# A change to a kernel

A Trainium2 kernel in raw Bass. Each change is traced through the code before it is run; then its result is given, and at the end why.

## The inputs

From the reference program:

~~~python
D_MODEL = 1024
BATCH = 1
SEQ = 256
DEPTH = 2
DEC_BATCH = 8
DEC_SEQ = 8
PAST_LEN = 2048
PAGE_SIZE = 128
D_MIX = 2 * D_MODEL
HG_WIDTH = D_MIX // 2
HG_KDIM = 128
HG_HEADS = HG_WIDTH // HG_KDIM
HG_VDIM = HG_WIDTH // HG_HEADS
HG_CHUNK = 32
LB_FLOOR = 1e-30
M_DINNER = D_MIX - HG_WIDTH
M_HEADDIM = 64
M_HEADS = M_DINNER // M_HEADDIM
M_DSTATE = 128
M_GROUPS = 2
CONV_W = 4
CONV_DIM = M_DINNER + 2 * M_GROUPS * M_DSTATE
M_CHUNK = 64
DT_MIN = 0.001
DT_MAX = 0.1
D_FF = 2816
EPS = 1e-6
PROJ_SIZES = (HG_HEADS * HG_KDIM, HG_HEADS * HG_KDIM, HG_HEADS * HG_VDIM, HG_HEADS * HG_VDIM, M_DINNER, CONV_DIM, M_HEADS)
D_PROJ = sum(PROJ_SIZES)
PROJ_SPLITS = tuple(int(s) for s in np.cumsum(PROJ_SIZES)[:-1])
kernel_name = "hymba_hgrn2_mamba2_macaron_step"
_drawn_inputs = setup_inputs
def setup_inputs(seed: int = 0) -> dict:
    key = jax.random.key(seed)
    ks = jax.random.split(key, 24)
    f32 = jnp.float32
    def nrm(k, shape, fan):
        return jax.random.normal(k, shape, f32) * (fan ** -0.5)
    def gauss(k, shape, s=1.0):
        return jax.random.normal(k, shape, f32) * s
    dt = jnp.exp(jax.random.uniform(ks[9], (DEPTH, M_HEADS), f32) * (math.log(DT_MAX) - math.log(DT_MIN)) + math.log(DT_MIN))
    return {
        "x_prompt": gauss(ks[0], (BATCH, SEQ, D_MODEL)),
        "x_sample": gauss(ks[1], (DEC_BATCH, DEC_SEQ, D_MODEL)),
        "state_hgrn": gauss(ks[2], (DEPTH, DEC_BATCH, HG_HEADS, HG_KDIM, HG_VDIM), 0.5),
        "state_ssm": gauss(ks[3], (DEPTH, DEC_BATCH, M_HEADS, M_HEADDIM, M_DSTATE), 0.5),
        "state_conv": gauss(ks[4], (DEPTH, DEC_BATCH, CONV_W - 1, CONV_DIM)),
        "w_in": nrm(ks[5], (DEPTH, D_MODEL, D_PROJ), D_MODEL),
        "hg_lb_logits": gauss(ks[6], (DEPTH, HG_HEADS * HG_KDIM)),
        "conv_w": nrm(ks[7], (DEPTH, CONV_W, CONV_DIM), CONV_W),
        "conv_b": gauss(ks[8], (DEPTH, CONV_DIM), 0.02),
        "dt_bias": dt + jnp.log(-jnp.expm1(-dt)),
        "a_log": jnp.log(jax.random.uniform(ks[10], (DEPTH, M_HEADS), f32, minval=1.0, maxval=16.0)),
        "d_skip": 1.0 + gauss(ks[11], (DEPTH, M_HEADS), 0.1),
        "hg_norm_w": 1.0 + gauss(ks[12], (DEPTH, HG_WIDTH), 0.05),
        "ssm_norm_w": 1.0 + gauss(ks[13], (DEPTH, M_DINNER), 0.05),
        "w_out": nrm(ks[14], (DEPTH, D_MIX, D_MODEL), D_MIX),
        "ffn1_w_gate": nrm(ks[15], (DEPTH, D_MODEL, D_FF), D_MODEL),
        "ffn1_w_up": nrm(ks[16], (DEPTH, D_MODEL, D_FF), D_MODEL),
        "ffn1_w_down": nrm(ks[17], (DEPTH, D_FF, D_MODEL), D_FF),
        "ffn2_w_gate": nrm(ks[18], (DEPTH, D_MODEL, D_FF), D_MODEL),
        "ffn2_w_up": nrm(ks[19], (DEPTH, D_MODEL, D_FF), D_MODEL),
        "ffn2_w_down": nrm(ks[20], (DEPTH, D_FF, D_MODEL), D_FF),
        "norm_gain": 1.0 + gauss(ks[21], (DEPTH, 6, D_MODEL), 0.05),
    }
def setup_inputs(seed=0):
    import zlib
    import numpy as np
    out = dict(_drawn_inputs(seed))
    spreads = {}
    factors = {}
    for name, (base, spread) in spreads.items():
        noise = np.random.default_rng([zlib.crc32(name.encode()), seed]).standard_normal(out[name].shape)
        drawn = base * np.exp(spread * noise) if base else spread * noise
        out[name] = __import__('jax').numpy.asarray(drawn.astype(out[name].dtype))
    for name, factor in factors.items():
        out[name] = (out[name] * factor).astype(out[name].dtype)
    return out
~~~

## The kernel

This version passes the check below. Parts that the changes do not touch are left out, as marked.

~~~python
from contextlib import ExitStack
import concourse.bass as bass
from concourse import mybir
F32 = mybir.dt.float32
F32R = mybir.dt.float32r
I32 = mybir.dt.int32
U8 = mybir.dt.uint8
ACT = mybir.ActivationFunctionType
ALU = mybir.AluOpType
ds = bass.ds
P = 128
LAYERS = 2
D = 1024
DT_ = D // P
SEQ = 256
NB, SL = 8, 8
NS = NB * SL
T = SEQ + NS
FF = 2816
FT = FF // P
KD = 128
HH_ = 8
HG = 4
MH, HD = 16, 64
PAIRS = MH // 2
CT = 12
# ... lines 27 to 55 left out
TILES = ((0, 128), (128, 128), (256, 64))
TURNS = (0, 2, 1)
# ... lines 58 to 63 left out
    def __init__(self, ctx, nc, name, per_layer, before=0):
        self.sem = ctx.enter_context(nc.semaphore(name))
        self.per_layer, self.before = per_layer, before
    def after(self, l, n):
        return l * self.per_layer + (n + self.before)
# ... lines 69 to 71 left out
def build(nc, a, o, ctx):
    base = (nc.sbuf_base + 31) // 32 * 32
    top = nc.sbuf_usable_end
    def place(name, shape, dtype, at):
        size = 4 if dtype in (F32, F32R, I32) else 1
        n = size
        for s in shape[1:]:
            n *= s
        assert at + n <= top, (name, at + n, top)
        return nc.alloc_sbuf_tensor_at(name, shape, dtype, offset=at), (at + n + 31) // 32 * 32
# ... lines 82 to 94 left out
    IDENT, at = place("IDENT", [P, P], F32, at)
# ... lines 96 to 121 left out
    XROW, e = place("XROW", [P, 3, D], F32, arena)
# ... lines 123 to 132 left out
    IBK, e = place("IBK", [NS, NB], I32, e)
    FB, e = place("FB", [NS, 2, NB], F32, e)
# ... lines 135 to 158 left out
    QM, _ = place("QM", [P, 2, HG, P], F32, e)
    VF0, e = place("VF0", [P, HG, T], F32, e)
# ... lines 161 to 167 stand in the diff
    VM, e = place("VM", [NS, NB // 2, KD], F32, e)
    YT, e = place("YT", [P, 2, KD], F32, e)
# ... lines 170 to 174 left out
    APC, e1 = place("APC", [P, 3, HG, 32], F32, e1)
# ... lines 176 to 186 left out
    XC, e = place("XC", [P, CT, T], F32, e)
    Z, _ = place("Z", [P, PAIRS, T], F32, at_hl + 8 * T * 4)
    at_dtx = e
    DTX, e = place("DTX", [P, 3, MH * HD], F32, e)
    BTOK, ebt = place("BTOK", [P, 3, 2 * P], F32, e)
# ... lines 192 to 196 left out
    SIN2, e6 = place("SIN2", [P, NB, KD], F32, at_acc)
    WXB, e6 = place("WXB", [P, MH * HD], F32, e6)
    assert e6 <= at_acc + 2 * 4 * XBW * 4
# ... lines 200 to 204 left out
    BMK, eco = place("BMK", [NS, NB // 2, P], F32, eco)
    assert eco <= at_hh + tail
    WX, e3 = place("WX", [P, 3, MH * HD], F32, at_xb)
# ... lines 208 to 214 stand in the diff
    YX, e4 = place("YX", [P, 2, 2, HD], F32, at_xh)
    SP, e4 = place("SP", [P, 2, P], F32, e4)
# ... lines 217 to 219 left out
    SQS, _ = place("SQS", [P, PAIRS, T], F32, at_xb)
    PS = ctx.enter_context(nc.psum_tensor("PS", [P, 8, 512], F32))
# ... lines 222 to 225 left out
    def sig(name, per_layer=0, before=0):
        return Signal(ctx, nc, name, per_layer, before)
    consts_done = sig("consts_done")
    iota_done = sig("iota_done")
# ... lines 230 to 236 stand in the diff
    lb_exp = sig("lb_exp")
    const_step = sig("const_step")
# ... lines 239 to 262 left out
    fk_ready = sig("fk_ready", 2 * 8)
    q_ready = sig("q_ready", 1 + 2)
# ... lines 265 to 277 stand in the diff
    ktok_ready = sig("ktok_ready", 2 * 3)
    sp1_ready = sig("sp1_ready", 2)
# ... lines 280 to 283 left out
    hs_in = tuple(sig(f"hs_in{s}", 2 * 16 * n) for s, n in enumerate(SLOT_HEADS))
    hs_stored = tuple(sig(f"hs_stored{s}", 2 * 16 * n, 16) for s, n in enumerate(SLOT_HEADS))
# ... lines 286 to 326 left out
    csturn_ready = sig("csturn_ready", 1)
    co_ready = sig("co_ready", 1)
    co_stored = sig("co_stored", 32)
    xturn_ready = sig("xturn_ready", 3)
# ... lines 331 to 336 stand in the diff
    ht1p_ready = sig("ht1p_ready", 1)
    ht1_ready = sig("ht1_ready", 1)
    span_ready = sig("span_ready", 2 * PAIRS)
    seg_ready = sig("seg_ready", PAIRS)
    e_ready = sig("e_ready", 4 * PAIRS)
    st_ready = sig("st_ready", 2 * PAIRS)
    ms_in = tuple(sig(f"ms_in{s}", 16 * n) for s, n in enumerate((3, 3, 2)))
    ms_stored = tuple(sig(f"ms_stored{s}", 16 * n, 16) for s, n in enumerate((3, 3, 2)))
# ... lines 345 to 351 stand in the diff
    ydone = sig("ydone", PAIRS)
    tri8p_step = sig("tri8p_step")
    supd_ready = sig("supd_ready", PAIRS)
    sdecayed = sig("sdecayed", PAIRS)
    spn_ready = sig("spn_ready", PAIRS)
    ssm_new = sig("ssm_new", PAIRS)
# ... lines 358 to 364 left out
    ysn_ready = sig("ysn_ready", PAIRS)
# ... lines 366 to 375 left out
    @block.sync
# ... lines 377 to 383 stand in the diff
            src = w[ds(l, 1), :, ds(c0, 256)].rearrange("o (k p) c -> p (o k) c", p=P)
            sp.dma_start(RAW[:, slot, :].rearrange("p (k c) -> p k c", c=256), src).then_inc(raw_landed[slot].sem, 16)
        def fetch_rows(l, w, u, r0):
            slot, n, _ = u
            sp.wait_ge(lo_ready.sem, lo_ready.after(l, n) + (1 - 2))
            src = w[ds(l, 1), ds(r0, 256), :].rearrange("o (k p) c -> p (o k) c", p=P)
            sp.dma_start(RAW[:, slot, :].rearrange("p (k c) -> p k c", c=D), src).then_inc(raw_landed[slot].sem, 16)
# ... lines 391 to 398 left out
        def ssm_state_in(l, i):
            sp.wait_ge(ms_stored[i % 3].sem, ms_stored[i % 3].after(l, i // 3 * 16))
            sp.dma_start(SIN[i % 3][:],
                         a["state_ssm"][ds(l, 1), :, 2 * i:2 * i + 2].rearrange("o b h p n -> (h p) (o b) n")
                         ).then_inc(ms_in[i % 3].sem, 16)
        def ssm_states_out(l, i):
            sp.wait_ge(spn_ready.sem, spn_ready.after(l, i + 1))
            sp.dma_start(o["ssm_prompt"][ds(l, 1), 0, 2 * i:2 * i + 2].rearrange("o h p n -> (o h p) n"),
                         SP[:, i % 2, :]).then_inc(sp_stored[i % 2].sem, 16)
            sp.wait_ge(ssm_new.sem, ssm_new.after(l, i + 1))
            sp.dma_start(o["ssm_sample"][ds(l, 1), :, 2 * i:2 * i + 2].rearrange("o b h p n -> (h p) (o b) n"),
                         SIN[i % 3][:]).then_inc(ms_stored[i % 3].sem, 16)
        for l in range(LAYERS):
# ... lines 412 to 420 left out
            for s in hs_stored:
                sp.wait_ge(s.sem, s.after(l, s.per_layer))
# ... lines 423 to 426 left out
            sp.wait_ge(xc_ready.sem, xc_ready.after(l, 2))
# ... lines 428 to 438 left out
        for c in range(4):
            d = slice(2 * P * c, 2 * P * c + 2 * P)
            sp.wait_ge(yout_ready.sem, 2 * c + 2)
            sp.dma_start(o["y_prompt"][0, :, d].rearrange("(n p) d -> p n d", p=P), YROW[:, 0:2, d]).then_inc(y_stored.sem, 16)
            sp.dma_start(o["y_sample"].rearrange("b t d -> (b t) d")[:, d], YROW[0:NS, 2, d]).then_inc(y_stored.sem, 16)
        sp.wait_ge(y_stored.sem, 128)
    @block.gpsimd
    def _(pool):
        nc.gpsimd.iota(IT[:], pattern=[[1, P]], base=0, channel_multiplier=0).then_inc(iota_done.sem, 1)
        nc.gpsimd.iota(IS[:], pattern=[[0, P]], base=0, channel_multiplier=1).then_inc(iota_done.sem, 1)
        nc.gpsimd.iota(IBK[:], pattern=[[-SL, NB]], base=0, channel_multiplier=1).then_inc(iota_done.sem, 1)
        nc.gpsimd.memset(WDT[:, :, MH:32], 0.0).then_inc(wdt_zero.sem, 1)
        pool.wait_ge(const_step.sem, 8)
        nc.gpsimd.tensor_tensor(DSEL[:], IDENT[:, 0:MH], IDENT[:, 32:32 + MH], ALU.add).then_inc(dsel_ready.sem, 1)
        for j in (2, 3):
            pool.wait_ge(dsel_ready.sem, j - 1)
            nc.gpsimd.tensor_tensor(DSEL[:], DSEL[:], IDENT[:, 32 * j:32 * j + MH], ALU.add).then_inc(dsel_ready.sem, 1)
        def blocked(src, n):
            return (src.rearrange("p (o v) -> p o v", o=1).broadcast_to([NS, NB // 2, n]),
                    BLK4[:].rearrange("p (b o) -> p b o", o=1).broadcast_to([NS, NB // 2, n]))
        def parted_queries(l, g):
# ... lines 460 to 462 left out
            for r in range(2):
                c = slice(SL * r, SL * r + SL)
                nc.gpsimd.tensor_copy(
                    QM[:, r].rearrange("p h (j c) -> p h j c", c=32)[:, :, :, c],
                    W[:, 0, :, SEQ:T].rearrange("p h (j c) -> p h j c", c=2 * SL)[:, :, :, c]).then_inc(qm_ready.sem, 1)
        def hgrn(l, g):
# ... lines 469 to 474 left out
            nc.gpsimd.tensor_tensor(SUF[:], one, one, ALU.mult).then_inc(hgz_ready.sem, 1)
# ... lines 476 to 481 stand in the diff
                    pool.wait_ge(upd_ready.sem, upd_ready.after(l, g * 4 + h))
                if g == 1 and h == 0:
                    pool.wait_ge(ohl_ready.sem, ohl_ready.after(l, 1))
                nc.gpsimd.tensor_tensor(VM[:], *blocked(VTOK[0:NS, 2, h * KD:(h + 1) * KD], KD),
# ... lines 486 to 492 left out
                nc.gpsimd.tensor_tensor(
                    s[:], s[:],
                    PROJ[g][0][:, h, SEQ + SL - 1:T:SL].rearrange("p (b o) -> p b o", o=1).broadcast_to([P, NB, KD]),
                    ALU.mult).then_inc(decayed.sem, 1)
        def blocked_keys(g):
            nc.gpsimd.tensor_tensor(
                BMK[:], BTOK[0:NS, 2, g * P:(g + 1) * P].rearrange("p (o v) -> p o v", o=1).broadcast_to([NS, NB // 2, P]),
                BLK4[:].rearrange("p (b o) -> p b o", o=1).broadcast_to([NS, NB // 2, P]), ALU.mult).then_inc(bmk_ready.sem, 1)
        def mamba(l):
            pool.wait_ge(xb_ready.sem, xb_ready.after(l, 12))
            pool.wait_ge(upd_ready.sem, upd_ready.after(l, 8))
            nc.gpsimd.tensor_tensor(CS[:, :, 0:3], XB[:, :, SEQ:PADP],
                                    ONES[:, 0:1].rearrange("p (a b) -> p a b", a=1).broadcast_to([P, CT, 3]),
                                    ALU.mult).then_inc(cs_ready.sem, 1)
            nc.gpsimd.tensor_copy(
                CS[:, :, 3:27].rearrange("p c (b j) -> p c b j", j=3),
                XB[:, :, PADP:].rearrange("p c (b j) -> p c b j", j=PADS)[:, :, :, SL:]).then_inc(cs_ready.sem, 1)
            pool.wait_ge(hs_stored[2].sem, hs_stored[2].after(l, 32))
            nc.gpsimd.memset(CM[:], 0.0).then_inc(cm_ready.sem, 1)
            pool.wait_ge(cm_ready.sem, cm_ready.after(l, 1))
            pool.wait_ge(rem_ready.sem, rem_ready.after(l, 3))
            pool.wait_ge(xc_ready.sem, xc_ready.after(l, 6))
            for r in range(2):
                c = slice(SL * r, SL * r + SL)
# ... lines 517 to 522 stand in the diff
                nc.gpsimd.tensor_tensor(
                    WX[0:tn, n, :].rearrange("p (h d) -> p h d", d=HD),
                    DTX[0:tn, n, :].rearrange("p (h d) -> p h d", d=HD),
                    REM[0:tn, n, :].rearrange("p (h o) -> p h o", o=1).broadcast_to([tn, MH, HD]),
                    ALU.mult).then_inc(wx_ready.sem, 1)
                if j == 0:
                    nc.gpsimd.tensor_tensor(
                        WXB[:].rearrange("p (h d) -> p h d", d=HD), DTX[:, 0, :].rearrange("p (h d) -> p h d", d=HD),
                        REM[:, 3, :].rearrange("p (h o) -> p h o", o=1).broadcast_to([P, MH, HD]), ALU.mult).then_inc(wx_ready.sem, 1)
# ... lines 532 to 534 left out
            for i in range(PAIRS):
# ... lines 536 to 562 left out
    def _(act):
        def copy(out, in_, scale=1.0):
            return nc.scalar.activation(out, in_, ACT.Copy, scale=scale)
        def split_hi(l, u):
# ... lines 567 to 569 left out
            copy(WH[:, slot, :], RAW[:, slot, :]).then_inc(hi_ready.sem, 1)
# ... lines 571 to 586 left out
        for s in (s2_stored, *hs_stored, *ms_stored, *sp_stored):
            copy(FREE[:], EPST[:]).then_inc(s.sem, 16)
            act.wait_ge(s.sem, 16)
        for n in (0, 2):
            t0, tn = TILES[n]
# ... lines 592 to 598 left out
        def inverse_root(l, n, to, ps):
# ... lines 600 to 602 left out
            nc.scalar.activation(RINV[:], RINV[:], ACT.Exp, scale=-0.5).then_inc(rinv_ready.sem, 1)
        def pre_norm(l, i):
            to, ready = (HH, ah_ready) if i == 1 else (XH, xh_ready)
            for n, k in enumerate(ENTRY):
                x_of(l, i, n)
                copy(to[:, k], X[:, k], gain(l, 2 * i, k)).then_inc(ready.sem, 1)
# ... lines 609 to 611 left out
            if l == 0 and i == 0:
                nc.scalar.activation(LBW[:, 3:5], LBW[:, 3:5], ACT.Exp).then_inc(lb_exp.sem, 1)
                nc.scalar.activation(PALL[:, :, C_A:C_A + MH], PALL[:, :, C_A:C_A + MH], ACT.Exp).then_inc(lb_exp.sem, 1)
            inverse_root(l, 2 * i + 1, RINV[:], PS[:, 7, 0:T])
            if i == 1:
                split_hi(l, ahead(unit(U_IN)))
                for c in range(4):
                    act.wait_ge(xn_ready.sem, xn_ready.after(l, 2 * c + 2))
                    copy(XH[:, 2 * c:2 * c + 2], XN[:, 2 * c:2 * c + 2]).then_inc(xh_ready.sem, 1)
# ... lines 621 to 629 left out
        def ffn(l, f, up, down):
            def pair(j, par, gate, up_):
# ... lines 632 to 637 left out
                copy(HH[:, ds(j * 2 - 22 * f, 2), :], HF[:, par]).then_inc(hh_ready.sem, 1)
# ... lines 639 to 647 left out
            copy(HH[:, 20:22, :], HF[:, 0]).then_inc(hh_ready.sem, 1)
# ... lines 649 to 662 left out
        def projected(l, g, c):
# ... lines 664 to 680 left out
            elif c < 4:
                if g == 0 and c == 2:
                    return
                copy(qf[:, h], ps, QSCALE).then_inc(q_ready.sem, 1)
            elif c < 6:
                copy(vf[:, h], ps).then_inc(v_ready.sem, 1)
# ... lines 687 to 690 left out
        def conv_input(l, j):
# ... lines 692 to 695 left out
            copy(XB[:, 2 * j:2 * j + 2, CW - 1:PADP], PS[:, 6:8, 0:SEQ]).then_inc(xb_ready.sem, 1)
            copy(XB[:, 2 * j:2 * j + 2, PADP:].rearrange("p c (b j) -> p c b j", j=PADS)[:, :, :, CW - 1:],
                 PS[:, 6:8, SEQ:T].rearrange("p c (b j) -> p c b j", j=SL)).then_inc(xb_ready.sem, 1)
            split_hi(l, ahead(u))
        def values(l, g):
            for j, n in enumerate(TURNS):
                tn = TILES[n][1]
                act.wait_ge(vturn_ready.sem, vturn_ready.after(l, g * 3 + j + 1))
                copy(VTOK[0:tn, n, :], PS[0:tn, 4 + j % 2, :]).then_inc(vtok_ready.sem, 1)
# ... lines 705 to 713 left out
        def conv_silu(l, q):
            act.wait_ge(tap_ready.sem, tap_ready.after(l, 12 * q + 12))
            nc.scalar.activation(XC[:, 4 * q:4 * q + 4, 0:SEQ], ACC[q][:, :, 0:SEQ], ACT.Silu).then_inc(xc_ready.sem, 1)
            nc.scalar.activation(
                XC[:, 4 * q:4 * q + 4, SEQ:].rearrange("p c (b j) -> p c b j", j=SL),
                ACC[q][:, :, PADP:].rearrange("p c (b j) -> p c b j", j=PADS)[:, :, :, 0:SL], ACT.Silu).then_inc(xc_ready.sem, 1)
# ... lines 720 to 724 left out
            split_hi(l, ahead(u))
        def tops(l, g):
# ... lines 727 to 744 stand in the diff
                    if half and j <= LAST_UNIT[g]:
                        projected(l, 1, j) if g == 0 else conv_input(l, j) if j < 6 else gate(l, 0)
# ... lines 747 to 756 left out
            if g == 1:
                act.wait_ge(cturn_ready.sem, cturn_ready.after(l, 1))
                for c in range(3):
                    copy(XB[:, c::3, PADP:].rearrange("p q (b j) -> p q b j", j=PADS)[:, :, :, 0:CW - 1],
                         PS[:, 5, c * 96:(c + 1) * 96].rearrange("p (b j q) -> p q b j", b=NB, q=4)).then_inc(pads_ready.sem, 1)
            for j, n in enumerate(TURNS):
                tn = TILES[n][1]
                act.wait_ge(kturn_ready.sem, kturn_ready.after(l, g * 3 + j + 1))
                copy(KTOK[0:tn, n, :], PS[0:tn, j, :]).then_inc(ktok_ready.sem, 1)
# ... lines 766 to 768 left out
            copy(S1[:], PS[:, 4, :].rearrange("p (h v) -> p h v", v=KD)).then_inc(s1_ready.sem, 1)
# ... lines 770 to 788 left out
            nc.scalar.activation(RTO[:], RTO[:], ACT.Exp, scale=-0.5).then_inc(orinv_ready.sem, 1)
# ... lines 790 to 797 left out
            copy(HH[:, 4 * g:4 * g + 4, :], SQO[:]).then_inc(ohh_ready.sem, 1)
# ... lines 799 to 801 left out
        def softplus(l):
            nc.scalar.preload_act_table_set("natural_log_exp_and_others")
            for f in range(2):
                for r, n in ROWS:
                    if f == 0:
                        act.wait_ge(dt_step.sem, dt_step.after(l, 4))
                        nc.scalar.activation(DTW[r, 2, n], DTW[r, 1, n], ACT.Exp).then_inc(dt_exp.sem, 1)
# ... lines 809 to 811 left out
        def mamba(l):
# ... lines 813 to 816 left out
            for k, (r, n) in enumerate(ROWS):
                nc.scalar.activation(REM[r, n], PS[r, 1, 0:48].rearrange("p (n h) -> p n h", h=MH)[:, n], ACT.Exp).then_inc(rem_ready.sem, 1)
            nc.scalar.activation(REM[:, 3], PS[:, 1, 48:64], ACT.Exp).then_inc(rem_ready.sem, 1)
            nc.scalar.activation(ECX[:], PS[:, 1, 80:144].rearrange("p (n c) -> p n c", c=32)[:, :, 0:MH], ACT.Exp).then_inc(ecx_ready.sem, 1)
            for r in (slice(0, MH), slice(32, 32 + MH)):
                copy(CUMT[r, :], PS[r, 0, 0:T]).then_inc(cum_ready.sem, 1)
            for r, n in ROWS:
                copy(CUMS[r, n], PS[r, 1, 64:112].rearrange("p (n h) -> p n h", h=MH)[:, n]).then_inc(cum_ready.sem, 1)
# ... lines 825 to 829 left out
            act.wait_ge(csturn_ready.sem, csturn_ready.after(l, 1))
            copy(CO[:].rearrange("p (b c) -> p b c", b=3), PS[0:27, 0:3, :]).then_inc(co_ready.sem, 1)
# ... lines 832 to 834 left out
            def decays(i):
                act.wait_ge(span_ready.sem, span_ready.after(l, 2 * i + 1))
# ... lines 837 to 843 stand in the diff
                for h in range(2):
                    r = slice(HD * h, HD * h + HD)
                    nc.scalar.activation(DEC[r, i % 2], PS[r, 4 + h, SEQ + SL - 1:T:SL], ACT.Exp).then_inc(e_ready.sem, 1)
            def tokens(j):
# ... lines 848 to 850 left out
                copy(BTOK[0:tn, n, :], PS[0:tn, 5 if j == 1 else 2, 0:2 * P]).then_inc(btok_ready.sem, 1)
# ... lines 852 to 860 left out
            copy(HT1[:].rearrange("p (g c) -> p g c", g=2), PS[:, 4:6, :]).then_inc(ht1_ready.sem, 1)
            nc.scalar.preload_act_table_set("exp_and_others")
            act.wait_ge(ecx_ready.sem, ecx_ready.after(l, 1))
            for i in range(PAIRS):
# ... lines 865 to 867 left out
                copy(HTS[:].rearrange("p (c b) n -> p c (b n)", c=2), PS[:, 6:8, :]).then_inc(hts_ready.sem, 1)
                act.wait_ge(yx_raw.sem, yx_raw.after(l, i + 1))
                if i:
                    act.wait_ge(y_ready.sem, y_ready.after(l, i))
                for s in range(2):
                    for h in range(2):
                        c = P * s + HD * h
                        copy(YX[:, s, h], PS[:, 1, c:c + HD], ECX[:, s, 2 * i + h:2 * i + h + 1]).then_inc(yx_ready.sem, 1)
                act.wait_ge(sp_stored[i % 2].sem, sp_stored[i % 2].after(l, i // 2 * 16))
                copy(SP[:, i % 2], PS[:, 1, 2 * P:3 * P]).then_inc(spn_ready.sem, 1)
                if i + 1 < PAIRS:
# ... lines 879 to 890 left out
            nc.scalar.activation(SQS[:, 0:2], SQS[:, 0:2], ACT.Exp, scale=-0.5).then_inc(srinv_ready.sem, 1)
            split_hi(l, unit(U_OUT + 2))
            act.wait_ge(co_stored.sem, co_stored.after(l, 32))
            for c in range(4):
# ... lines 895 to 897 left out
                copy(HH[:, 8 + 2 * c:10 + 2 * c, :], Z[:, 2 * c:2 * c + 2]).then_inc(yh_ready.sem, 1)
# ... lines 899 to 922 left out
        for c in range(4):
            d = slice(2 * P * c, 2 * P * c + 2 * P)
            act.wait_ge(yout_turned.sem, c + 1)
            copy(YROW[:, 0:2, d], PS[:, 2 * c, :].rearrange("p (n d) -> p n d", n=2)).then_inc(yout_ready.sem, 1)
            copy(YROW[0:NS, 2, d], PS[0:NS, 2 * c + 1, 0:2 * P]).then_inc(yout_ready.sem, 1)
    @block.vector
    def _(dve):
        V = nc.vector
# ... lines 931 to 951 left out
        V.tensor_scalar(IDENT[:], FIT[:], 0.0, None, ALU.is_equal).then_inc(const_step.sem, 1)
# ... lines 953 to 955 left out
        V.scalar_tensor_tensor(TRI8[:], FIX[0:NS, 0:NS], 8.0, TRI[0:NS, 0:NS], ALU.is_lt, ALU.mult).then_inc(const_step.sem, 1)
        V.scalar_tensor_tensor(USTR8[:], FIX[0:NS, 0:NS], 8.0, USTR[0:NS, 0:NS], ALU.is_lt, ALU.mult).then_inc(const_step.sem, 1)
# ... lines 958 to 960 left out
        V.tensor_copy(TRI8P[:].rearrange("p (j c) -> p j c", c=32)[:, :, 0:2 * SL],
                      TRI8[:].rearrange("p (j c) -> p j c", c=2 * SL)).then_inc(tri8p_step.sem, 1)
# ... lines 963 to 965 left out
        V.tensor_copy(MASK[:, 0], IDENT[:]).then_inc(const_step.sem, 1)
        V.tensor_tensor(MASK[:, 1:8], FGE[:, 0:7], FGE[:, 1:8], ALU.subtract).then_inc(const_step.sem, 1)
        V.tensor_scalar(FB[:, 0], IBK[:], 0.0, None, ALU.is_ge).then_inc(const_step.sem, 1)
        V.tensor_scalar(FB[:, 1], IBK[:], float(SL), None, ALU.is_ge).then_inc(const_step.sem, 1)
# ... lines 970 to 978 left out
        t0, tn = TILES[1]
# ... lines 980 to 990 left out
        for h in range(2):
            r = slice(HD * h, HD * h + HD)
            V.tensor_copy(PALL[r, :, C_DSK:C_DSK + PAIRS], pc[r, 2, :, h::2]).then_inc(params_done.sem, 1)
# ... lines 994 to 1099 left out
        def halves(buf, m):
# ... lines 1101 to 1103 left out
            v = buf[:, :, 0:SEQ].rearrange("p h (n two m) -> p h n two m", two=2, m=m)
# ... lines 1105 to 1107 left out
        def pick(l, g, i):
            b = 3 * (i % 2)
            q = V.copy_predicated(APC[:, 0:2].rearrange("p n h t -> p (n h) t"), MASKC[:, i:i + 1, :].broadcast_to([P, 2 * HG, 32]),
                                  PS[:, b, 0:2 * HG * 32].rearrange("p (h t) -> p h t", t=32))
            if i < 4:
                q = V.copy_predicated(APC[0:NS, 2], MASKC[0:NS, i:i + 1, :].broadcast_to([NS, HG, 32]),
                                      PS[0:NS, b, 2 * HG * 32:3 * HG * 32].rearrange("p (h t) -> p h t", t=32))
# ... lines 1115 to 1122 left out
        def older_tap(l, q, j):
            for c in range(4):
# ... lines 1125 to 1128 left out
                    dve.wait_ge(tap_ready.sem, tap_ready.after(l, 12 * q + 4 * (j - 1) + c + 1))
                acc = ACC[q][:, c, 0:CVW]
# ... lines 1131 to 1137 stand in the diff
                dve.wait_ge(q_first.sem, q_first.after(l, 1))
            w1, w2 = halves(W[:, 1], 1)
# ... lines 1140 to 1239 left out
        def spans(l, i):
            dve.wait_ge(seg_ready.sem, seg_ready.after(l, i + 1))
# ... lines 1242 to 1251 stand in the diff
        def mamba(l):
            for q in (1, 2):
# ... lines 1254 to 1257 left out
            for j, n in enumerate(TURNS):
# ... lines 1259 to 1261 left out
                V.tensor_tensor(DTX[0:tn, n, :].rearrange("p (h d) -> p h d", d=HD),
                                PS[0:tn, b:b + 2, :].rearrange("p b (h d) -> p (b h) d", d=HD),
                                DTT[0:tn, n, :].rearrange("p (h o) -> p h o", o=1).broadcast_to([tn, MH, HD]),
# ... lines 1265 to 1273 left out
            def weigh(i):
                g = i // 4
                dve.wait_ge(e_ready.sem, e_ready.after(l, 4 * i + 1))
# ... lines 1277 to 1283 stand in the diff
                if i + 1 < PAIRS:
                    spans(l, i + 1)
# ... lines 1286 to 1289 left out
                if i + 1 < PAIRS:
# ... lines 1291 to 1293 left out
                dve.wait_ge(y_ready.sem, y_ready.after(l, i + 1))
                V.scalar_tensor_tensor(XC[:, i], XC[:, i], col(C_DSK + i), PS[:, 0, 0:T], ALU.mult, ALU.add).then_inc(ydone.sem, 1)
            dve.wait_ge(z_ready.sem, z_ready.after(l, 4))
            dve.wait_ge(ydone.sem, ydone.after(l, PAIRS))
            for g in range(2):
                V.tensor_tensor(Z[:, 4 * g:4 * g + 4], XC[:, 4 * g:4 * g + 4], Z[:, 4 * g:4 * g + 4], ALU.mult).then_inc(yz_ready.sem, 1)
# ... lines 1300 to 1307 left out
            for k in range(PAIRS):
# ... lines 1309 to 1359 left out
    def _(pe):
        def hold_clock(bank, count):
            for _ in range(count):
                q = pe.matmul(PS[:, bank, T:T + P], IDENT[:], IDENT[:], start=True, stop=True)
# ... lines 1364 to 1366 left out
        for _ in range(2):
# ... lines 1368 to 1374 stand in the diff
            q.then_inc(x_turned.sem, 1)
        pe.wait_ge(params_in.sem, 16 * 9)
        for l in range(LAYERS):
            pe.transpose(PS[:, 6, l * NROW_A:(l + 1) * NROW_A], PROWA[:, l, :], IDENT[0:NROW_A, 0:NROW_A])
            pe.transpose(PS[:, 7, l * 48:(l + 1) * 48], PROWB[:, l, :], IDENT[0:48, 0:48])
# ... lines 1380 to 1490 left out
        def turn(src, n, bank, sem):
            t0, tn = TILES[n]
# ... lines 1493 to 1532 left out
        def hgrn(l, g):
# ... lines 1534 to 1566 left out
            if g == 1:
                for c in range(3):
                    q = pe.transpose(PS[:, 5, c * 96:(c + 1) * 96], CROW[:, c * P:(c + 1) * P], IDENT[0:96, 0:96])
# ... lines 1570 to 1581 stand in the diff
                    pe.wait_ge(pads_ready.sem, pads_ready.after(l, 3))
                for h in range(HG):
                    c = slice(h * KD, (h + 1) * KD)
                    q = pe.matmul(PS[:, 4 + n, c], KTOK[:, n, c], VTOK[:, n, c], start=True, stop=True)
                q.then_inc(s.sem, 1)
            pe.wait_ge(s1_ready.sem, s1_ready.after(l, g + 1))
            for h in range(HG):
                c = slice(h * KD, (h + 1) * KD)
                s = h % 3
                pe.wait_ge(hs_in[s].sem, hs_in[s].after(l, 16 * (g * SLOT_HEADS[s] + h // 3 + 1)))
# ... lines 1592 to 1598 stand in the diff
                    for j in range(4):
                        p = slice(32 * j, 32 * j + 32)
                        q = pe.matmul(PS[p, h, T:T + P], QM[:, r, h, p], HSIN[g][s][:, 2 * j + r], start=False, stop=(r == 1),
                                      skip_group_check=True)
# ... lines 1603 to 1614 left out
                pe.matmul(PS[:, h, SEQ:T].rearrange("p (j c) -> p j c", c=2 * SL), YT[:, h % 2],
                          IDENT[:].rearrange("p (j c) -> p j c", c=32)[:, :, 0:2 * SL], start=False, stop=True,
                          skip_group_check=True).then_inc(o_ready.sem, 1)
# ... lines 1618 to 1631 left out
        def mamba(l):
# ... lines 1633 to 1663 left out
            q.then_inc(csturn_ready.sem, 1)
# ... lines 1665 to 1667 left out
            def turned(j):
                t0, tn = TILES[TURNS[j]]
                b, bb = (3, 5) if j == 1 else (0, 2)
                for k in range(10):
                    c = (k % 4) * P
                    q = pe.transpose(PS[0:tn, (b + k // 4) if k < 8 else bb, c:c + P], XC[:, k, t0:t0 + tn], IDENT[:])
# ... lines 1674 to 1686 left out
            for j, n in enumerate(TURNS):
                t0, tn = TILES[n]
                b, c = ((6, 0), (6, 2 * P), (7, 0))[j]
                for g in range(2):
                    q = pe.matmul(PS[0:tn, b, c + g * P:c + g * P + tn], XC[:, 8 + g, t0:t0 + tn], XC[:, 10 + g, t0:t0 + tn],
# ... lines 1692 to 1694 left out
            pe.wait_ge(wx_ready.sem, wx_ready.after(l, 1))
            pe.wait_ge(dtx_ready.sem, dtx_ready.after(l, 2))
            pe.wait_ge(btok_ready.sem, btok_ready.after(l, 2))
            for g in range(2):
                q = pe.matmul(PS[:, 4 + g, :], BTOK[:, 0, g * P:(g + 1) * P], WX[:, 0, g * 512:(g + 1) * 512], start=True, stop=True)
            q.then_inc(ht1p_ready.sem, 1)
# ... lines 1701 to 1706 stand in the diff
                pe.wait_ge(ms_in[i % 3].sem, ms_in[i % 3].after(l, (i // 3 + 1) * 16))
                if i:
                    pe.wait_ge(hts_ready.sem, hts_ready.after(l, i))
# ... lines 1710 to 1715 stand in the diff
                for b in range(2):
# ... lines 1717 to 1730 stand in the diff
                if i == 0:
                    pe.wait_ge(cm_ready.sem, cm_ready.after(l, 3))
# ... lines 1733 to 1735 left out
                        q = pe.matmul(PS[p, 1, P:2 * P], CM[:, g, r, p], HTS[:, 2 * j + r], start=(r == 0), stop=(r == 1))
                q.then_inc(yx_raw.sem, 1)
# ... lines 1738 to 1756 stand in the diff
            by_rows(l, unit(U_OUT), 0, first=True)
            pe.wait_ge(sqssum_ready.sem, sqssum_ready.after(l, 4))
            for g in range(2):
                for b, t, n in SPARE:
                    q = pe.matmul(PS[:, b + 2 * g, T:T + n], ONES[:], SQS[:, 4 * g, t:t + n], start=False, stop=True,
                                  skip_group_check=True)
# ... lines 1763 to 1785 left out
        for c in range(4):
            pe.wait_ge(x_ready.sem, x_ready.after(LAYERS, 0) - 6 + 2 * c)
            for kk in range(2):
                for n, (t0, tn) in enumerate(TILES):
                    d = n * 2 * P + kk * P if n < 2 else kk * P
                    q = pe.transpose(PS[0:tn, 2 * c + n // 2, d:d + P], X[:, 2 * c + kk, t0:t0 + tn], IDENT[:])
            q.then_inc(yout_turned.sem, 1)
_INS = ("x_prompt", "x_sample", "state_hgrn", "state_ssm", "state_conv", "w_in", "hg_lb_logits", "conv_w", "conv_b",
# ... lines 1794 to 1809 left out
    return tuple(r.results[0][name] for name, _ in _OUTS)
~~~

## The check

Each version is built for the chip and then run in the instruction-level simulator with its race detector on. The run must end, and the outputs must be finite and agree with the reference within bounds. A version can fail by a data race, a semaphore race, a deadlock, NaN or inf, wrong values, a read of memory that it has not written, or a refusal by the build. The simulator fills memory that was never written with NaN and refuses most reads of bytes that still belong to an earlier tile.

## Change 1, to the kernel above

~~~diff
--- before.py
+++ after.py
@@ -161,7 +161,7 @@
     PROJ = ((PRE0, KF0, QF0, VF0, GO0), (PRE1, KF1, QF1, VF1, GO1))
     at_apr = e
     APR, e = place("APR", [P, 2, HG, P], F32, e)
-    ASM, e = place("ASM", [NS, HG, NS], F32, e)
+    ASM, e = place("ASM", [P, HG, NS], F32, e)
     VTOK, e = place("VTOK", [P, 3, HG * KD], F32, e)
     at_ktok = e
     KTOK, e = place("KTOK", [P, 3, HG * KD], F32, e)
@@ -208,7 +208,7 @@
     HT1, e3 = place("HT1", [P, MH * HD], F32, e3)
     assert e3 <= at_xb + CT * XBW * 4
     ST, _ = place("ST", [P, 2, 2, 2, P], F32, ebt)
-    STS, e7 = place("STS", [NS, 2, 2, NS], F32, e6)
+    STS, e7 = place("STS", [P, 2, 2, NS], F32, e6)
     DEC, e7 = place("DEC", [P, 2, NB], F32, e7)
     ECX, e7 = place("ECX", [P, 2, MH], F32, e7)
     assert e7 <= at_acc + 2 * 4 * XBW * 4
@@ -230,7 +230,7 @@
     params_in = sig("params_in")
     params_turned = sig("params_turned")
     params_done = sig("params_done")
-    x_rows_in = tuple(sig(f"x_rows_in{n}") for n in range(3))
+    x_rows_in = tuple(sig(f"x_rows_in{n}") for n in range(2))
     bank_free = sig("bank_free", 6)
     x_turned = sig("x_turned")
     lb_step = sig("lb_step")
@@ -265,13 +265,12 @@
     q_first = sig("q_first", 1)
     v_ready = sig("v_ready", 2 * 2)
     go_ready = sig("go_ready", 2 * 2)
-    hgz_ready = sig("hgz_ready", 2 * 4)
+    hgz_ready = sig("hgz_ready", 2 * 5)
     w_ready = sig("w_ready", 2 * 16)
     tree_ready = sig("tree_ready", 2 * 14)
     score_ready = sig("score_ready", 2 * 8)
     picked = sig("picked", 2 * TREE_END)
-    spread_ready = sig("spread_ready", 2 * 6)
-    tops_ready = sig("tops_ready", 2 * 3)
+    apr_ready = sig("apr_ready", 2 * 9)
     vturn_ready = sig("vturn_ready", 2 * 3)
     vtok_ready = sig("vtok_ready", 2 * 3)
     kturn_ready = sig("kturn_ready", 2 * 3)
@@ -331,6 +330,7 @@
     dtx_ready = sig("dtx_ready", 3)
     btok_ready = sig("btok_ready", 3)
     g_ready = sig("g_ready", 2)
+    st_used = sig("st_used", PAIRS)
     gm_ready = sig("gm_ready", 3)
     wx_ready = sig("wx_ready", 4)
     bmk_ready = sig("bmk_ready", 2)
@@ -345,7 +345,7 @@
     hts_turned = sig("hts_turned", PAIRS)
     hts_ready = sig("hts_ready", PAIRS)
     y_ready = sig("y_ready", PAIRS)
-    cm_ready = sig("cm_ready", 3)
+    cm_ready = sig("cm_ready", 5)
     ecx_ready = sig("ecx_ready", 1)
     yx_raw = sig("yx_raw", PAIRS)
     yx_ready = sig("yx_ready", 4 * PAIRS)
@@ -377,7 +377,7 @@
     def _(sp):
         for n in range(2):
             sp.dma_start(XROW[:, n, :], a["x_prompt"][0, n * P:(n + 1) * P, :]).then_inc(x_rows_in[n].sem, 16)
-        sp.dma_start(XROW[0:NS, 2, :], a["x_sample"].rearrange("b t d -> (b t) d")).then_inc(x_rows_in[2].sem, 16)
+        sp.dma_start(XROW[0:NS, 2, :], a["x_sample"].rearrange("b t d -> (b t) d")).then_inc(x_rows_in[1].sem, 16)
         def fetch_columns(l, w, u, c0):
             slot, n, _ = u
             sp.wait_ge(lo_ready.sem, lo_ready.after(l, n) + (1 - 2))
@@ -476,6 +476,9 @@
             nc.gpsimd.memset(APR[:], 0.0).then_inc(hgz_ready.sem, 1)
             nc.gpsimd.memset(ASM[:], 0.0).then_inc(hgz_ready.sem, 1)
             nc.gpsimd.memset(APC[:], 0.0).then_inc(hgz_ready.sem, 1)
+            pool.wait_ge(hgz_ready.sem, hgz_ready.after(l, g * 5 + 4))
+            nc.gpsimd.memset(VTOK[NS:P, 2, :], 0.0).then_inc(hgz_ready.sem, 1)
+            pool.wait_ge(hgz_ready.sem, hgz_ready.after(l, g * 5 + 5))
             for h in range(HG):
                 pool.wait_ge(vtok_ready.sem, vtok_ready.after(l, g * 3 + 2))
                 if h:
@@ -517,6 +520,12 @@
                 nc.gpsimd.tensor_copy(
                     CM[:, :, r].rearrange("p g (j c) -> p g j c", c=32)[:, :, :, c],
                     XC[:, 10:12, SEQ:T].rearrange("p g (j c) -> p g j c", c=2 * SL)[:, :, :, c]).then_inc(cm_ready.sem, 1)
+            pool.wait_ge(csturn_ready.sem, csturn_ready.after(l, 1))
+            pool.wait_ge(cm_ready.sem, cm_ready.after(l, 3))
+            nc.gpsimd.memset(DTX[NS:P, 2, :], 0.0).then_inc(cm_ready.sem, 1)
+            pool.wait_ge(cm_ready.sem, cm_ready.after(l, 4))
+            nc.gpsimd.memset(STS[NS:P], 0.0).then_inc(cm_ready.sem, 1)
+            pool.wait_ge(cm_ready.sem, cm_ready.after(l, 5))
             for j, n in enumerate(TURNS):
                 tn = TILES[n][1]
                 pool.wait_ge(dtx_ready.sem, dtx_ready.after(l, j + 1))
@@ -727,18 +736,18 @@
             act.wait_ge(picked.sem, picked.after(l, (g + 1) * TREE_END))
             for j in range(4):
                 p = slice(32 * j, 32 * j + 32)
-                copy(APR[p, :, :, p].rearrange("p n h t -> p (n h) t"), APC[p, 0:2].rearrange("p n h t -> p (n h) t")).then_inc(spread_ready.sem, 1)
+                copy(APR[p, :, :, p].rearrange("p n h t -> p (n h) t"), APC[p, 0:2].rearrange("p n h t -> p (n h) t")).then_inc(apr_ready.sem, 1)
             for j in range(2):
                 p = slice(32 * j, 32 * j + 32)
-                copy(ASM[p, :, p], APC[p, 2]).then_inc(spread_ready.sem, 1)
+                copy(ASM[p, :, p], APC[p, 2]).then_inc(apr_ready.sem, 1)
             act.wait_ge(score_ready.sem, score_ready.after(l, g * 8 + 7))
             for j in (0, 2):
                 p, c = slice(32 * j, 32 * j + 32), slice(32 * j + 32, 32 * j + 64)
                 copy(APR[p, :, :, c].rearrange("p n h t -> p (n h) t"),
-                     PS[p, 0, 0:2 * HG * 32].rearrange("p (h t) -> p h t", t=32)).then_inc(tops_ready.sem, 1)
+                     PS[p, 0, 0:2 * HG * 32].rearrange("p (h t) -> p h t", t=32)).then_inc(apr_ready.sem, 1)
             act.wait_ge(score_ready.sem, score_ready.after(l, g * 8 + 8))
             copy(APR[0:64, :, :, 64:P].rearrange("p n h t -> p (n h) t"),
-                 PS[0:64, 3, :].rearrange("p (h t) -> p h t", t=64)).then_inc(tops_ready.sem, 1)
+                 PS[0:64, 3, :].rearrange("p (h t) -> p h t", t=64)).then_inc(apr_ready.sem, 1)
         def hgrn(l, g):
             def beside(place):
                 for j, half in HALVES[place]:
@@ -837,7 +846,7 @@
                 nc.scalar.activation(ST[:, i % 2].rearrange("p n h t -> p (n h t)"), ST[:, i % 2].rearrange("p n h t -> p (n h t)"), ACT.Exp
                                      ).then_inc(e_ready.sem, 1)
                 act.wait_ge(span_ready.sem, span_ready.after(l, 2 * i + 2))
-                nc.scalar.activation(STS[:, i % 2].rearrange("p h t -> p (h t)"), STS[:, i % 2].rearrange("p h t -> p (h t)"), ACT.Exp
+                nc.scalar.activation(STS[0:NS, i % 2].rearrange("p h t -> p (h t)"), STS[0:NS, i % 2].rearrange("p h t -> p (h t)"), ACT.Exp
                                      ).then_inc(e_ready.sem, 1)
                 if i > 1:
                     act.wait_ge(sdecayed.sem, sdecayed.after(l, i - 1))
@@ -1131,7 +1140,7 @@
                 V.scalar_tensor_tensor(acc, XB[:, k, j:j + CVW], col(C_CW + CT * j + k), acc, ALU.mult, ALU.add).then_inc(tap_ready.sem, 1)
         def first_weighted(l, g):
             pre, kf, qf = PROJ[g][0:3]
-            dve.wait_ge(hgz_ready.sem, hgz_ready.after(l, g * 4 + 4))
+            dve.wait_ge(hgz_ready.sem, hgz_ready.after(l, g * 5 + 5))
             dve.wait_ge(fk_ready.sem, fk_ready.after(l, g * 8 + 8))
             dve.wait_ge(q_ready.sem, q_ready.after(l, 2 * g + 1))
             if g == 0:
@@ -1242,10 +1251,10 @@
             if i == 0:
                 dve.wait_ge(cum_ready.sem, cum_ready.after(l, 4))
             if i > 1:
-                dve.wait_ge(y_ready.sem, y_ready.after(l, i - 1))
+                dve.wait_ge(st_used.sem, st_used.after(l, i - 1))
             for n, (t0, tn) in enumerate(TILES):
                 for h in range(2):
-                    q = V.tensor_scalar(ST[:, i % 2, n, h] if n < 2 else STS[:, i % 2, h], PS[0:tn, 4 + h, t0:t0 + tn],
+                    q = V.tensor_scalar(ST[:, i % 2, n, h] if n < 2 else STS[0:NS, i % 2, h], PS[0:tn, 4 + h, t0:t0 + tn],
                                         CUMS[0:tn, n, 2 * i + h:2 * i + h + 1], 0.0, ALU.subtract, ALU.min)
                 if n:
                     q.then_inc(span_ready.sem, 1)
@@ -1277,7 +1286,7 @@
                 s = ST[:, i % 2]
                 V.tensor_tensor(s, s, GM[:, 0:2, g:g + 1, :].broadcast_to([P, 2, 2, P]), ALU.mult).then_inc(st_ready.sem, 1)
                 dve.wait_ge(e_ready.sem, e_ready.after(l, 4 * i + 2))
-                s = STS[:, i % 2]
+                s = STS[0:NS, i % 2]
                 V.tensor_tensor(s, s, GM[0:NS, 2, g:g + 1, 0:NS].broadcast_to([NS, 2, NS]), ALU.mult).then_inc(st_ready.sem, 1)
             weigh(0)
             for i in range(PAIRS):
@@ -1368,7 +1377,7 @@
             pe.matmul(PS[:, 5, 0:8], ONES[:], ONES[:, 0:8], start=True, stop=True).then_inc(unit_done.sem, 1)
         pe.wait_ge(consts_done.sem, 1)
         for n, (t0, tn) in enumerate(TILES):
-            pe.wait_ge(x_rows_in[n].sem, 16)
+            pe.wait_ge(x_rows_in[min(n, 1)].sem, 16 * max(n, 1))
             for k in range(DT_):
                 c = (k % 4) * P
                 q = pe.transpose(PS[:, 2 * n + k // 4, c:c + tn], XROW[0:tn, n, k * P:(k + 1) * P], IDENT[0:tn, 0:tn])
@@ -1570,12 +1579,11 @@
                 q.then_inc(cturn_ready.sem, 1)
             beside(7)
             pe.wait_ge(w_ready.sem, w_ready.after(l, g * 16 + 16))
-            pe.wait_ge(tops_ready.sem, tops_ready.after(l, g * 3 + 2))
+            pe.wait_ge(apr_ready.sem, apr_ready.after(l, g * 9 + 8))
             for j, n in enumerate(TURNS):
                 turn(W[:, 1], n, j, kturn_ready)
             beside(8)
-            pe.wait_ge(spread_ready.sem, spread_ready.after(l, g * 6 + 6))
-            pe.wait_ge(tops_ready.sem, tops_ready.after(l, g * 3 + 3))
+            pe.wait_ge(apr_ready.sem, apr_ready.after(l, g * 9 + 9))
             for n, s in enumerate((sp1_ready, sp2_ready)):
                 pe.wait_ge(ktok_ready.sem, ktok_ready.after(l, g * 3 + 2 * n + 1))
                 if g == 1:
@@ -1592,7 +1600,9 @@
                 pe.matmul(PS[:, h, 0:P], VTOK[:, 0, c], APR[:, 0, h], start=True, stop=True)
                 pe.matmul(PS[:, h, P:SEQ], VTOK[:, 1, c], APR[:, 1, h], start=False, stop=False, skip_group_check=True)
                 pe.matmul(PS[:, h, P:SEQ], S1[:, h], W[:, 0, h, P:SEQ], start=False, stop=True, skip_group_check=True)
-                pe.matmul(PS[:, h, SEQ:T], VTOK[0:NS, 2, c], ASM[:, h], start=False, stop=False, skip_group_check=True)
+                if h == 0:
+                    pe.wait_ge(hgz_ready.sem, hgz_ready.after(l, g * 5 + 5))
+                pe.matmul(PS[:, h, SEQ:T], VTOK[:, 2, c], ASM[:, h], start=False, stop=False, skip_group_check=True)
                 if h == 0:
                     pe.wait_ge(qm_ready.sem, qm_ready.after(l, 3 * g + 3))
                 for r in range(2):
@@ -1701,6 +1711,13 @@
             pe.wait_ge(gm_ready.sem, gm_ready.after(l, 3))
             pe.wait_ge(btok_ready.sem, btok_ready.after(l, 3))
             pe.wait_ge(dtx_ready.sem, dtx_ready.after(l, 3))
+            def weighted_back(i):
+                pe.wait_ge(yx_ready.sem, yx_ready.after(l, 4 * i + 4))
+                pe.matmul(PS[:, 0, P:SEQ], YX[:, 0].rearrange("p h d -> p (h d)"), IDENT[:], start=False, stop=True,
+                          skip_group_check=True)
+                pe.matmul(PS[:, 0, SEQ:T].rearrange("p (j c) -> p j c", c=2 * SL), YX[:, 1].rearrange("p h d -> p (h d)"),
+                          IDENT[:].rearrange("p (j c) -> p j c", c=32)[:, :, 0:2 * SL], start=False, stop=True,
+                          skip_group_check=True).then_inc(y_ready.sem, 1)
             for i in range(PAIRS):
                 g = i // 4
                 cc = slice(i * P, (i + 1) * P)
@@ -1710,6 +1727,15 @@
                 for b in range(NB):
                     q = pe.transpose(PS[:, 6 + b // 4, (b % 4) * P:(b % 4 + 1) * P], SIN[i % 3][:, b], IDENT[:])
                 q.then_inc(hts_turned.sem, 1)
+                if i:
+                    weighted_back(i - 1)
+                    pe.wait_ge(spn_ready.sem, spn_ready.after(l, i))
+                else:
+                    pe.wait_ge(ht1_ready.sem, ht1_ready.after(l, 1))
+                    pe.wait_ge(wx_ready.sem, wx_ready.after(l, 4))
+                pe.matmul(PS[:, 1, 2 * P:3 * P], WXB[:, cc], BTOK[:, 0, g * P:(g + 1) * P], start=True, stop=False)
+                pe.matmul(PS[:, 1, 2 * P:3 * P], WX[:, 1, cc], BTOK[:, 1, g * P:(g + 1) * P], start=False, stop=True)
+                pe.matmul(PS[:, 1, 0:P], XC[:, 10 + g, P:SEQ], HT1[:, cc], start=True, stop=True)
                 pe.wait_ge(bmk_ready.sem, bmk_ready.after(l, g + 1))
                 if i:
                     pe.wait_ge(ssm_new.sem, ssm_new.after(l, i))
@@ -1717,14 +1743,6 @@
                     r = slice(32 * b, 32 * b + 32)
                     q = pe.matmul(PS[:, 2 + b, :], WX[r, 2, cc], BMK[r].rearrange("p b n -> p (b n)"), start=True, stop=True)
                 q.then_inc(supd_ready.sem, 1)
-                if i:
-                    pe.wait_ge(spn_ready.sem, spn_ready.after(l, i))
-                else:
-                    pe.wait_ge(ht1_ready.sem, ht1_ready.after(l, 1))
-                    pe.wait_ge(wx_ready.sem, wx_ready.after(l, 4))
-                pe.matmul(PS[:, 1, 2 * P:3 * P], WXB[:, cc], BTOK[:, 0, g * P:(g + 1) * P], start=True, stop=False)
-                pe.matmul(PS[:, 1, 2 * P:3 * P], WX[:, 1, cc], BTOK[:, 1, g * P:(g + 1) * P], start=False, stop=True)
-                pe.matmul(PS[:, 1, 0:P], XC[:, 10 + g, P:SEQ], HT1[:, cc], start=True, stop=True)
                 if i + 1 < PAIRS:
                     running_sums(i + 1)
                 pe.wait_ge(hts_ready.sem, hts_ready.after(l, i + 1))
@@ -1738,19 +1756,16 @@
                 pe.wait_ge(st_ready.sem, st_ready.after(l, 2 * i + 2))
                 if i:
                     pe.wait_ge(ydone.sem, ydone.after(l, i))
+                else:
+                    pe.wait_ge(cm_ready.sem, cm_ready.after(l, 5))
                 for n, (t0, tn) in enumerate(TILES):
-                    for h in range(2):
-                        c = (2 * i + h) * HD
-                        pe.matmul(PS[HD * h:HD * h + HD, 0, t0:t0 + tn], DTX[0:tn, n, c:c + HD],
-                                  ST[:, i % 2, n, h] if n < 2 else STS[:, i % 2, h], start=(n == 0), stop=(n == 0),
-                                  skip_group_check=True)
-                pe.wait_ge(yx_ready.sem, yx_ready.after(l, 4 * i + 2))
-                pe.matmul(PS[:, 0, P:SEQ], YX[:, 0].rearrange("p h d -> p (h d)"), IDENT[:], start=False, stop=True,
-                          skip_group_check=True)
-                pe.wait_ge(yx_ready.sem, yx_ready.after(l, 4 * i + 4))
-                pe.matmul(PS[:, 0, SEQ:T].rearrange("p (j c) -> p j c", c=2 * SL), YX[:, 1].rearrange("p h d -> p (h d)"),
-                          IDENT[:].rearrange("p (j c) -> p j c", c=32)[:, :, 0:2 * SL], start=False, stop=True,
-                          skip_group_check=True).then_inc(y_ready.sem, 1)
+                    for j in range(4):
+                        c = 2 * i * HD + 32 * j
+                        q = pe.matmul(PS[32 * j:32 * j + 32, 0, t0:t0 + tn], DTX[:, n, c:c + 32],
+                                      ST[:, i % 2, n, j // 2] if n < 2 else STS[:, i % 2, j // 2], start=(n == 0), stop=(n == 0),
+                                      skip_group_check=True)
+                q.then_inc(st_used.sem, 1)
+            weighted_back(PAIRS - 1)
             pe.wait_ge(ohl_ready.sem, ohl_ready.after(l, 2))
             pe.wait_ge(ydone.sem, ydone.after(l, PAIRS))
             pe.wait_ge(spn_ready.sem, spn_ready.after(l, PAIRS))
~~~

### Trace

1. The hunks in order.
 - `ASM` and `STS` grow from `NS` to `P` partitions.
 - `x_rows_in` shrinks from three semaphores to two.
 - `hgz_ready` goes to 5 per group. `spread_ready` and `tops_ready` merge into `apr_ready`, 9 per group. `st_used` is new, one per pair. `cm_ready` goes from 3 to 5.
 - Sync: the `XROW[0:NS, 2]` load now increments `x_rows_in[1]`.
 - Pool: new memsets of `VTOK[NS:P, 2]`, `DTX[NS:P, 2]` and `STS[NS:P]`.
 - Scalar: the score copies increment `apr_ready`; the Exp on `STS` takes `0:NS`.
 - Vector: `first_weighted` waits for 5; `spans` waits on `st_used`; `STS` is sliced to `0:NS`.
 - PE: the x-row waits change, `apr_ready` waits replace the old ones, the `ASM` product contracts over 128 rows, `weighted_back` moves to the next trip, the state products move ahead of the `BMK` ones, and the y product is cut into four 32-row pieces.

2. Space for `ASM` and `STS`. `place` computes bytes from `shape[1:]` only. `ASM` is 4·64·4 = 1024 B and `STS` is 2·2·64·4 = 1024 B per partition in both versions. No address moves.

3. x rows, Sync side. The three loads are issued back to back:
 - `XROW[:, 0]` adds 16 to `x_rows_in[0]`.
 - `XROW[:, 1]` adds 16 to `x_rows_in[1]`.
 - `XROW[0:NS, 2]` adds 16 to `x_rows_in[1]`.
 
 No wait stands between the second and third loads.

4. x rows, PE side: `pe.wait_ge(x_rows_in[min(n, 1)].sem, 16 * max(n, 1))`.
 - n=0 waits for semaphore 0 at 16.
 - n=1 waits for semaphore 1 at 16.
 - n=2 waits for semaphore 1 at 32.
 
 The totals are 16 and 32, so none of these hangs. Is 16 on semaphore 1 proof that `XROW[:, 1]` has landed? The Trainium skill's page on DMA bandwidth and descriptors says that each of up to 16 engines posts its own +1, and that completion is not FIFO per issuing engine. It warns directly that two DMAs in flight on one semaphore let the later one's engine completions fill the count. The third load moves 64 partitions, half the bytes of the second. Nine increments from the second and seven from the third make 16 while part of `XROW[:, 1]` is still in flight. On HWDGE any engine the transfer does not use is also credited at once.

5. Does another line order them? The PE has just passed `consts_done` and `x_rows_in[0]` at 16, which concern other data. The n=1 transposes read `XROW[0:128, 1, ...]` directly after the wait. Nothing printed makes the third load wait for the second, nor the PE wait for 32 before n=1. The 16 can therefore be met by different increments, and the read is unprotected. This holds on every run, since nothing orders the two loads. On semaphore 1, only the n=2 wait, for the full 32, is sound.

6. Do the other semaphores in this kernel share in the same way? `params_in` is awaited at 16·9 and `y_stored` at 128, both apparently as totals. `ms_in[i % 3]` shares a slot, but `ms_stored` separates successive loads of that slot. The x-row case has no such separator.

7. `apr_ready`. Scalar increments 4 + 2 + 2 + 1 = 9 per group, matching `2 * 9`. The wait at 8 covers both bank-0 reads before `turn` writes bank 0; the wait at 9 covers the bank-3 read. All increments come from the in-order ScalarE queue, so each threshold has one meaning.

8. `hgz_ready`. The printed memsets plus the SUF op make 4, and the `VTOK` memset is the fifth. `first_weighted` and the PE wait for g·5+5. The Pool waits at g·5+4 and g·5+5 follow their own increments, so neither can block. Rows 64..127 of `VTOK[:, 2]` are zeroed before the `ASM` product reads them. Scalar writes only rows 0:64 of slot 2. Whether the g=1 memset is held behind g=0's PE reads rests on left-out Pool lines before the memsets.

9. `cm_ready`. The count is 1 memset + 2 copies + `DTX` + `STS` = 5. Before i=0's y product the PE waits for 5, so `DTX[64:128, 2]` and `STS[64:128]` hold zeros. The Exp and `weigh` touch only 0:NS, so the zeros survive. The added wait on `csturn_ready` needs only PE work issued earlier. The bytes that these rows share with older buffers are partly in left-out lines.

10. y product pieces. For j=0..3 the output is partitions 32j..32j+31 and the columns are `2*i*HD + 32*j`, with head j//2. j=1 gives the second half of head 0 and j=2 the start of head 1, so the values match the old form. M=32 at starts 0/32/64/96 is legal. Each n=0 product clears only its own quadrant of bank 0, and later products accumulate or overwrite as before.

11. Deadlock in the moved `weighted_back`? On trip i=1 the PE transposes, then waits for `yx_ready` at 4. Scalar gave that in trip 0 after `yx_raw` 1, which the PE sent in trip 0. That trip needed no `y_ready`. The PE then sends `y_ready` 1, which frees Scalar's trip-1 `YX` writes and Vector's `ydone` 1. The PE's later wait for `ydone` at i=1 comes after it. The last `weighted_back(7)` runs after the loop and precedes the wait for `ydone` 8. Vector's `spans(2)` needs `st_used` 1, sent in trip 0. No cycle appears in printed lines.

12. Bank 1 and `WX` order. Before the products overwrite `PS[:, 1]` in trip i, `spn_ready` i shows that Scalar finished `YX` and `SP` reads of trip i-1. `wx_ready` 4 at i=0 now precedes the `BMK` product, which only strengthens it.

13. Weighing. The one certain fault is the shared `x_rows_in[1]`: the wait at 16 is met by any mix of two unordered DMAs. It is met at the very start of the PE program, before any layer work. The underlying effect is also an early read of `XROW[:, 1]`, but the ambiguous wait itself is what a race check meets first. The forecast is a semaphore race.

Verdict before the run: it fails with a semaphore race (chance of passing: 4 in 100).

### Result

The version failed with a semaphore race.

~~~text
SemaphoreRace: PE (I-5013) waits for semaphore $106 x_rows_in1 >= 16, which can be met by SP (I-161) (incremented it to 16) and also by SP (I-162) (incremented it to 32): on hardware the wait may pass after either.
~~~

## Trying a fix

Steps 4 and 5 found this fault: the PE's wait for `x_rows_in1` at 16 (I-5013) can be met by I-161, the `XROW[:, 1]` load, or by I-162, the `XROW[0:NS, 2]` load. The repair must give the third load a semaphore of its own again, as nothing orders the two.

~~~diff
--- before.py
+++ after.py
@@ -231,5 +231,5 @@
     params_turned = sig("params_turned")
     params_done = sig("params_done")
-    x_rows_in = tuple(sig(f"x_rows_in{n}") for n in range(2))
+    x_rows_in = tuple(sig(f"x_rows_in{n}") for n in range(3))
     bank_free = sig("bank_free", 6)
     x_turned = sig("x_turned")
@@ -378,5 +378,5 @@
         for n in range(2):
             sp.dma_start(XROW[:, n, :], a["x_prompt"][0, n * P:(n + 1) * P, :]).then_inc(x_rows_in[n].sem, 16)
-        sp.dma_start(XROW[0:NS, 2, :], a["x_sample"].rearrange("b t d -> (b t) d")).then_inc(x_rows_in[1].sem, 16)
+        sp.dma_start(XROW[0:NS, 2, :], a["x_sample"].rearrange("b t d -> (b t) d")).then_inc(x_rows_in[2].sem, 16)
         def fetch_columns(l, w, u, c0):
             slot, n, _ = u
@@ -1378,5 +1378,5 @@
         pe.wait_ge(consts_done.sem, 1)
         for n, (t0, tn) in enumerate(TILES):
-            pe.wait_ge(x_rows_in[min(n, 1)].sem, 16 * max(n, 1))
+            pe.wait_ge(x_rows_in[n].sem, 16)
             for k in range(DT_):
                 c = (k % 4) * P
~~~

Each row load now has one semaphore, and each PE wait for 16 counts one load only, so the ambiguity is gone. The semaphore count rises by one; `spread_ready` and `tops_ready` became `apr_ready` while `st_used` was added, so the total equals that of the passing kernel. The rest of the change has not run yet: the `VTOK`, `DTX` and `STS` memsets and the moved `weighted_back` could still hide a race behind left-out lines, which is the main risk. Chance of passing: 77 in 100.

The patched version passed the check.

The run confirms that the shared count was the fault and that the rest of change 1 passes together with the patch; no hunk was tested alone, and the patched version was not run on a chip. The patch cures the fault but gives up the merge to two semaphores. "The repair must give the third load a semaphore of its own again" is too strong: a wait for the full 32 at n=1 also proves both loads.

## Why change 1 failed

The deciding rule is that a wait must not be satisfiable by different increments that nothing orders. The message states it, and the Trainium skill's page on DMA bandwidth and descriptors supports it, since one DMA's 16 arrives as separate steps. Before the change, `for n in range(3)` gave each load its own semaphore. On a chip the n=1 transposes could read partitions of `XROW` not yet loaded, giving wrong x values (not run).

The trace in hindsight. Step 4 decided it, and step 5 closed the search for another ordering line. The patched version has 16 on each `x_rows_in`, 9 per group for `apr_ready`, 5 per group for `hgz_ready` and 5 per layer for `cm_ready`.

Step 8 leaves the g=1 `VTOK` memset against g=0's PE reads, and step 9 the shared bytes, to left-out lines. The failing result settles neither; the patched version keeps both places and passes the check, which clears them in the simulator only. The trace named no second fault, and the runs showed none.

To carry over. When a change merges the semaphores of several DMAs, check every wait on the merged one: with both loads in flight, a wait on it proves that either has landed only at the sum of their increments.
